# A change to a kernel

A Trainium2 kernel in raw Bass. Each change is traced through the code before it is run; then its result is given, and at the end why.

## The inputs

From the reference program:

~~~python
D_MODEL = 1024
BATCH = 1
SEQ = 1024
DEPTH = 1
D_MIX = D_MODEL
DIFF_WIDTH = D_MIX // 2
DIFF_HEADS = 4
DIFF_QK_DIM = 64
DIFF_V_DIM = DIFF_WIDTH // DIFF_HEADS
NSA_WIDTH = D_MIX - DIFF_WIDTH
NSA_HEADS = 8
NSA_HEAD_DIM = NSA_WIDTH // NSA_HEADS
NSA_KV_HEADS = 2
NSA_GROUP = NSA_HEADS // NSA_KV_HEADS
CMP_BLOCK = 32
CMP_STRIDE = 16
CMP_HIDDEN = 256
SEL_BLOCK = 64
SEL_TOPK = 8
N_LOCAL_BLOCKS = 2
FORCE_BONUS = 1000.0
WINDOW = 512
Q_BLOCK = 128
SEL_Q_BLOCK = 32
RMS_EPS = 1e-6
NEG_BIG = -1e30
COL_DIFF_Q = DIFF_HEADS * 2 * DIFF_QK_DIM
COL_DIFF_K = DIFF_HEADS * 2 * DIFF_QK_DIM
COL_DIFF_V = DIFF_WIDTH
COL_DIFF_Z = DIFF_WIDTH
COL_NSA_Q = NSA_WIDTH
COL_NSA_KV = 6 * NSA_KV_HEADS * NSA_HEAD_DIM
COL_NSA_Z = NSA_WIDTH
COL_NSA_GATE = 3 * NSA_HEADS
IN_COLS = COL_DIFF_Q + COL_DIFF_K + COL_DIFF_V + COL_DIFF_Z + COL_NSA_Q + COL_NSA_KV + COL_NSA_Z + COL_NSA_GATE
D_SSM = D_MODEL
SSM_HEAD_DIM = 64
SSM_HEADS = D_SSM // SSM_HEAD_DIM
SSM_GROUPS = 2
def setup_inputs(seed=0):
    out = dict(first_inputs(seed))
    for name, value in second_inputs(seed + 1).items():
        if name != "x":
            out[name + "_2"] = value
    return out
def setup_inputs(seed=0):
    import zlib
    import numpy as np
    out = dict(_drawn_inputs(seed))
    spreads = {}
    factors = {'norm_g': 2.929,
     'diff_q_norm_g': 5.6,
     'diff_k_norm_g': 7.11,
     'diff_lambda_q1': 64.0,
     'diff_lambda_k2': 3.408,
     'diff_subln_g': 17.455,
     'nsa_q_norm_g': 8.0,
     'nsa_k_norm_g': 8.0,
     'cmp_pos': 4.133,
     'cmp_b1': 8.0,
     'conv_b_2': 105.2,
     'd_skip_2': 200.0,
     'attn_sink_2': 62.125,
     'norm_mix_pre_2': 6.099,
     'a_log_2': 3.181,
     'ssm_norm_2': 29.694,
     'norm_mix_post_2': 22.71,
     'norm_mlp_pre_2': 22.489,
     'norm_mlp_post_2': 26.641}
    for name, (base, spread) in spreads.items():
        noise = np.random.default_rng([zlib.crc32(name.encode()), seed]).standard_normal(out[name].shape)
        drawn = base * np.exp(spread * noise) if base else spread * noise
        out[name] = __import__('jax').numpy.asarray(drawn.astype(out[name].dtype))
    for name, factor in factors.items():
        out[name] = (out[name] * factor).astype(out[name].dtype)
    return out
~~~

## The kernel

This version passes the check below. Parts that the changes do not touch are left out, as marked.

~~~python
import math
from contextlib import ExitStack
import concourse.bass as bass
from concourse import mybir
F32 = mybir.dt.float32
F32R = mybir.dt.float32r
BF16 = mybir.dt.bfloat16
I32 = mybir.dt.int32
ALU = mybir.AluOpType
ACT = mybir.ActivationFunctionType
AX_X = mybir.AxisListType.X
P = 128
SEQ = 1024
DM = 1024
NT = SEQ // P
KT = DM // P
EPS = 1e-6
MASKED = -1e30
# ... lines 19 to 24 left out
HD = 64
CMP_BLOCK, CMP_STRIDE, CMP_HIDDEN = 32, 16, 256
N_CMP = (SEQ - CMP_BLOCK) // CMP_STRIDE + 1
SEL_BLOCK = 64
N_SEL = SEQ // SEL_BLOCK
WINDOW = 512
# ... lines 31 to 33 left out
SSM_HEADS = 16
# ... lines 35 to 37 left out
ATT_HEADS = 16
ATT_KV = 4
WIN2 = 128
C_Z, C_XBC, C_DT, C_Q, C_K, C_V = 0, 1024, 2560, 2592, 3616, 3872
# ... lines 42 to 51 left out
    def at(self, name, kb, shape, dtype):
        self.n += 1
        return self.nc.alloc_sbuf_tensor_at(f"{name}_{self.n}", shape, dtype,
                                            offset=ARENA + CONST_KB * KB + int(kb * KB))
# ... lines 56 to 65 left out
class Chain:
    def __init__(self, eng, sem):
        self.eng, self.sem, self.n = eng, sem, 0
    def link(self, ins):
        ins.then_inc(self.sem, 1)
        self.n += 1
        self.eng.wait_ge(self.sem, self.n)
def f32(ap):
    return ap.bitcast(F32)
def constants_stage(nc, sem, mem, a, S):
    C = {}
# ... lines 77 to 79 left out
    mem.kept = mem.const_at
# ... lines 81 to 86 left out
    pool_s, dve_s = sem("const_pool"), sem("const_dve")
    S["gain1"] = sem("gain1")
    with nc.Block() as block:
        @block.sync
        def _(sp):
            sp.dma_start(C["gain"][:], a["norm_g"][0].partition_broadcast(P)).then_inc(S["gain1"], 16)
        @block.gpsimd
        def _(pool):
            ch = Chain(pool, pool_s)
            nc.gpsimd.iota(it[:], pattern=[[1, SEQ]], base=-(SEQ - P), channel_multiplier=-1).then_inc(pool_s, 1)
            nc.gpsimd.iota(itw[:], pattern=[[1, WINDOW + P]], base=-WINDOW, channel_multiplier=-1).then_inc(pool_s, 1)
# ... lines 98 to 103 left out
            ch.link(nc.gpsimd.affine_select(out=one16[:], in_=one16[:], compare_op=ALU.is_ge, fill=0.0,
                                            base=0, pattern=[[1, SEQ]], channel_multiplier=-SEL_BLOCK))
            ch.link(nc.gpsimd.affine_select(out=one16[:], in_=one16[:], compare_op=ALU.is_ge, fill=0.0,
                                            base=SEL_BLOCK - 1, pattern=[[-1, SEQ]], channel_multiplier=SEL_BLOCK))
            ch.link(nc.gpsimd.tensor_copy(C["blk1"][:], one16[:]))
            pool.wait_ge(dve_s, 2)
            ch.link(nc.gpsimd.affine_select(out=C["dist"][:], in_=C["dist"][:], compare_op=ALU.is_ge, fill=MASKED,
                                            base=SEQ - P, pattern=[[-1, SEQ]], channel_multiplier=1))
            ch.link(nc.gpsimd.affine_select(out=C["wdist"][:], in_=C["wdist"][:], compare_op=ALU.is_ge, fill=MASKED,
                                            base=WINDOW, pattern=[[-1, WINDOW + P]], channel_multiplier=1))
            ch.link(nc.gpsimd.affine_select(out=C["wdist"][:], in_=C["wdist"][:], compare_op=ALU.is_gt, fill=MASKED,
                                            base=0, pattern=[[1, WINDOW + P]], channel_multiplier=-1))
        @block.vector
        def _(dve):
            dve.wait_ge(pool_s, 2)
            nc.vector.tensor_copy(C["dist"][:], it[:]).then_inc(dve_s, 1)
# ... lines 120 to 126 stand in the diff
    with nc.Block() as block:
        if load:
            @block.sync
            def _(sp):
                load(sp)
        @block.vector
        def _(dve):
            ch = Chain(dve, dve_chain)
            def lo(t):
# ... lines 136 to 142 stand in the diff
                                            ALU.subtract).then_inc(lo_done, 1)
            for t in range(NT):
                if t >= 2:
                    dve.wait_ge(tr_ready, (t - 1) * halves)
                prep(dve, ch, t, rowbuf[t % 2]).then_inc(rows_ready, 1)
# ... lines 148 to 151 left out
        def _(pe):
            for t in range(NT):
                pe.wait_ge(rows_ready, t + 1)
                for h in range(halves):
                    u = t * halves + h
                    if u >= 8:
                        pe.wait_ge(lo_done, u - 7)
                    for i in range(4):
                        k = 4 * h + i
                        last = nc.tensor.transpose(psum[u % 8][:, i * P:(i + 1) * P],
                                                   rowbuf[t % 2][:, k * P:(k + 1) * P], ident[:])
                    last.then_inc(tr_ready, 1)
        @block.scalar
        def _(act):
            if act_prep:
# ... lines 167 to 177 stand in the diff
        self.act, self.dve, self.frees, self.k_needs = act, dve, frees, k_needs
        self.n_acc = NT if rows else 2 * (ncols // P)
def gemm_stage(nc, sem, name, mem, ring_kb, jobs, psum, pool_jobs=None):
    RAW, RING = 3, 3
    raw = [mem.at(f"{name}raw{i}", ring_kb + 2 * i, [P, 512], F32) for i in range(RAW)]
# ... lines 183 to 187 left out
    act_out, dve_out = sem(name + "_act_out"), sem(name + "_dve_out")
# ... lines 189 to 200 left out
    table = {w: {} for w in ("act", "dve")}
# ... lines 202 to 207 left out
    def wait_step_used(eng, n):
# ... lines 209 to 217 left out
        def _(sp):
            for n, (j, k) in enumerate(steps):
                if n >= RAW:
                    sp.wait_ge(lo_ready, n - RAW + 1)
                for view, c0 in jobs[j].w:
                    src = view(k)
                    dst = c0(raw[n % RAW]) if callable(c0) else raw[n % RAW][:, c0:c0 + src.shape[1]]
                    sp.dma_start(dst, src).then_inc(w_in[n % RAW], 16)
        if pool_jobs:
            @block.gpsimd
            def _(pool):
                pool_jobs(pool, act_out, dve_out, table)
# ... lines 230 to 302 left out
class Take:
    def __init__(self, run, on=lambda a: True):
        self.run, self.on = run, on
def even(a):
    return a % 2 == 0
# ... lines 308 to 313 left out
def w_view(w, col, n):
    return lambda k: w[k * P:(k + 1) * P, col:col + n]
# ... lines 316 to 331 left out
    in_s, pool_s, dve_s, act_s = sem("p1_in"), sem("p1_pool"), sem("p1_dve"), sem("p1_act")
    with nc.Block() as block:
        @block.sync
        def _(sp):
            for n, i in names:
                sp.dma_start(raw[:, i, :], a[n][0].partition_broadcast(P)).then_inc(in_s, 16)
            for i in range(3):
                sp.dma_start(raw[:, 3 + i, :], a["nsa_k_norm_g"][0, i].partition_broadcast(P)).then_inc(in_s, 16)
            for i, n in enumerate(("q1", "k1", "q2", "k2")):
                sp.dma_start(raw[:, 6 + i, :], a["diff_lambda_" + n][0].partition_broadcast(P)).then_inc(in_s, 16)
            sp.dma_start(C["subln"][:], a["diff_subln_g"][0].partition_broadcast(P)).then_inc(in_s, 16)
# ... lines 343 to 389 left out
        def _(act):
            act.wait_ge(dve_s, 20)
            nc.scalar.activation(C["lam"][:, 2:4], C["lam"][:, 0:2], ACT.Exp).then_inc(act_s, 1)
# ... lines 393 to 407 left out
    col = [sum(i.nm for i in items[:n]) for n in range(len(items))]
    banks, bank_end = [], []
    for s, (t, n) in enumerate(seq):
        it = items[n]
        blocks = [(m, hl) for hl in range(2 if it.key else 1) for m in range(it.nm)]
# ... lines 413 to 420 left out
        s, blocks = banks[b]
# ... lines 422 to 449 left out
            def evacuate(s):
                for b in range(bank_end[s - 1] if s else 0, bank_end[s]):
                    if b % 2 == 0:
                        act.wait_ge(tr_ready, b + 1)
                        for cols, dst, k in dests(b):
                            nc.scalar.activation(dst, psum[b % 8][:, cols].rearrange("p (m q) -> p m q", m=k),
                                                 ACT.Copy).then_inc(act_ev, 1)
# ... lines 457 to 503 left out
            def evacuate(s):
                for b in range(bank_end[s - 1] if s else 0, bank_end[s]):
                    if b % 2 == 1:
                        dve.wait_ge(tr_ready, b + 1)
                        for cols, dst, k in dests(b):
                            nc.vector.tensor_copy(dst, psum[b % 8][:, cols].rearrange("p (m q) -> p m q", m=k))\
                                .then_inc(dve_ev, 1)
# ... lines 511 to 540 left out
    w2 = mem.at("cw2", 142, [P, 2, 2, HD], F32)
# ... lines 542 to 553 left out
    aev, dev, h_s, hid_s = sem("c_aev"), sem("c_dev"), sem("c_h"), sem("c_hid")
# ... lines 555 to 557 left out
        src = psum[t % 4][p0:p0 + 64, :].rearrange("p (x v q) -> p x v q", x=2, v=2)
# ... lines 559 to 571 left out
        def _(pool):
            for x in range(2):
                for j in range(2):
                    nc.gpsimd.memset(hid[x][j][:], 0.0).then_inc(zero_s, 1)
            nc.gpsimd.memset(vbd[:], 0.0).then_inc(zero_s, 1)
            nc.gpsimd.memset(ones[:], 1.0).then_inc(zero_s, 1)
# ... lines 578 to 695 left out
    s_ready, e_in, e_out, p_ready = sem("cm_s"), sem("cm_ein"), sem("cm_eout"), sem("cm_p")
    t_ready, pT_ready, o_ready, chain = sem("cm_t"), sem("cm_pT"), sem("cm_o"), sem("cm_chain")
    sel_ready, selt_ready, selt_done, o_done = sem("cm_sel"), sem("cm_selt"), sem("cm_seltd"), sem("cm_od")
# ... lines 699 to 701 left out
        def _(pool):
            nc.gpsimd.memset(imp[:], 0.0).then_inc(one, 1)
# ... lines 704 to 722 left out
                    last = nc.tensor.transpose(psum[2][:, b * P:(b + 1) * P], p2[:, b, :], C["ident"][:])
# ... lines 724 to 742 left out
        def _(act):
            for t in range(NT):
                act.wait_ge(e_in, t + 1)
                nc.scalar.activation(sc[t % B][:], sc[t % B][:], ACT.Exp).then_inc(e_out, 1)
                act.wait_ge(t_ready, t + 1)
                nc.scalar.activation(pT[:], psum[2][:].rearrange("p (b q) -> p b q", b=4), ACT.Copy)\
                    .then_inc(pT_ready, 1)
# ... lines 750 to 811 left out
class Unit:
    def __init__(self, t, q, k_hi, k_lo, k0, table, scale, v, dv, sel, coef, out, add,
                 k1=None, sink=None, out_free=None, out_col=0):
        self.sink, self.out_free = sink, out_free
        self.out_col = out_col
        self.t, self.q, self.k_hi, self.k_lo, self.k0, self.table, self.scale = t, q, k_hi, k_lo, k0, table, scale
        self.v, self.dv, self.sel, self.coef, self.out, self.add = v, dv, sel, coef, out, add
        self.n = ((t + 1 if k1 is None else k1) - k0) * P
        self.kt = self.n // P
def attention_stage(nc, sem, name, mem, C, units, maps, psum2, psum, x_kb, pt_kb, stat_kb, store=None,
                    width=SEQ, slots=4, ahead=2, lag=1):
    XR = slots
    x = [mem.at(f"{name}x", x_kb + width / 256 * i, [P, width], F32) for i in range(XR)]
    pt = [mem.at(f"{name}pt", pt_kb + 2 * i, [P, 4, P], F32) for i in range(4)]
    st = mem.at(f"{name}st", stat_kb, [P, 16, 8], F32)
    s_ready, m_ready, e_ready = sem(name + "_s"), sem(name + "_m"), sem(name + "_e")
    p_ready, t_ready, aev, dev = sem(name + "_p"), sem(name + "_t"), sem(name + "_aev"), sem(name + "_dev")
    o_ready, o_done, chain = sem(name + "_o"), sem(name + "_od"), sem(name + "_chain")
# ... lines 830 to 838 left out
    bank, freed, user, b = [], [], {}, 0
# ... lines 840 to 845 left out
        user.update((m, s) for m in mine)
# ... lines 847 to 859 left out
    def evacuate(eng, c, copy, done):
        _, k, n = chunks[c]
        eng.wait_ge(t_ready, c + 1)
        if c >= 4:
            eng.wait_ge(o_ready, chunks[c - 4][0] + 1)
        copy(pt[c % 4][:, 0:n, :], psum[4 + c % 2][:, 0:n * P].rearrange("p (k q) -> p k q", k=n))\
            .then_inc(done, 1)
# ... lines 867 to 869 left out
            def _(sp):
                store(sp, o_done)
# ... lines 872 to 921 left out
            def copy(dst, src):
                return nc.scalar.activation(dst, src, ACT.Copy)
# ... lines 924 to 1008 left out
    rowbuf = [mem.at(f"{name}rb", kb + 4 * i, [P, DM], F32) for i in range(2)]
# ... lines 1010 to 1028 left out
    transposed_stage(nc, sem, name, C["ident"], DM, t_hi, t_lo, rowbuf, prep, psum, load=load, act_prep=act_prep)
# ... lines 1030 to 1049 left out
    psum = [big[:, 512 * i:512 * (i + 1)] for i in range(8)]
# ... lines 1051 to 1059 left out
    hT = [mem.at("hT", 89 + 32 * i, [P, KT, SEQ], F32R) for i in range(2)]
# ... lines 1061 to 1072 left out
    take_z, pool_jobs = silu_store(nc, "g1", sem, zst, {3: 0, 6: 512}, scr_z, None)
# ... lines 1074 to 1127 left out
    units = []
# ... lines 1129 to 1137 left out
    mT = [mem.at("mT", 89 + 32 * i, [P, KT, SEQ], F32R) for i in range(2)]
    zt = [mem.at("zt", 8 * i, [P, DM], F32) for i in range(2)]
    rowbuf = [mem.at("mrow", 73 + 4 * i, [P, DM], F32) for i in range(2)]
# ... lines 1141 to 1194 left out
def params2_stage(nc, sem, mem, a, C, x1_out):
    mem.const_at = mem.kept
# ... lines 1197 to 1211 left out
    in_s, pool_s, act_s, dve_s = sem("p2_in"), sem("p2_pool"), sem("p2_act"), sem("p2_dve")
    with nc.Block() as block:
# ... lines 1214 to 1227 left out
        def _(pool):
# ... lines 1229 to 1233 left out
            for name, fill in (("tri", 0.0), ("trineg", MASKED)):
                for d, sign in ((0, 1), (1, -1)):
                    ch.link(nc.gpsimd.affine_select(out=C[name][:, d, :], in_=C[name][:, d, :], compare_op=ALU.is_ge,
                                                    fill=fill, base=0, pattern=[[sign, P]], channel_multiplier=-sign))
            for d, row in ((0, P - 1), (1, 0)):
                ch.link(nc.gpsimd.affine_select(out=C["edge"][:, d, :], in_=C["edge"][:, d, :],
                                                compare_op=ALU.is_equal, fill=0.0, base=-row, pattern=[[0, P]],
                                                channel_multiplier=1))
            for half in range(2):
                ch.link(nc.gpsimd.affine_select(out=hot[:], in_=hot[:], compare_op=ALU.not_equal, fill=1.0,
                                                base=-SSM_HEADS * half, pattern=[[-1, SSM_HEADS], [0, P]],
                                                channel_multiplier=1))
        @block.scalar
        def _(act):
            act.wait_ge(in_s, 16 * 11)
            nc.scalar.activation(C["nA"][:], C["nA"][:], ACT.Exp).then_inc(act_s, 1)
        @block.vector
        def _(dve):
            dve.wait_ge(act_s, 1)
            nc.vector.tensor_scalar(C["nA"][:], C["nA"][:], -1.0, None, ALU.mult).then_inc(dve_s, 1)
            dve.wait_ge(pool_s, 12)
# ... lines 1255 to 1290 stand in the diff
    diag = mem.at("cdiag", kb + 12, [P, XBC_TILES - ND, CONV, P], F32)
    acc_s, acc_taken, chain = sem("cv_acc"), sem("cv_acc_taken"), sem("cv_chain")
    diag_s, pe_s, pe_taken = sem("cv_diag"), sem("cv_pe"), sem("cv_pe_taken")
    with nc.Block() as block:
        @block.vector
        def _(dve):
            nc.vector.memset(xraw[:, :, 0:2], 0.0).then_inc(chain, 1)
            nc.vector.memset(xraw[:, :, SEQ + 2:SEQ + 4], 0.0).then_inc(chain, 1)
            dve.wait_ge(chain, 2)
            n = 2
            for j0 in range(0, ND, 2):
# ... lines 1302 to 1360 left out
    aev, dev, cb = sem("sp_aev"), sem("sp_dev"), sem("sp_cb")
# ... lines 1362 to 1474 left out
    r_ready, e_ready, g_ready = sem("sd_r"), sem("sd_e"), sem("sd_g")
# ... lines 1476 to 1560 left out
    x_ready, s_ready, st_ready, o_ready, y_done, chain = (sem("ss_x"), sem("ss_s"), sem("ss_st"), sem("ss_o"),
                                                          sem("ss_y"), sem("ss_chain"))
# ... lines 1563 to 1629 left out
def post_stage(nc, sem, name, mem, C, rows, gain_dram, res_dram, out_dram, kb, stored, wait_stored=True):
    R = 4
# ... lines 1632 to 1635 left out
    sq_s, root_s, done, chain = sem(name + "_sq"), sem(name + "_root"), sem(name + "_done"), sem(name + "_chain")
    with nc.Block() as block:
        @block.sync
        def _(sp):
            sp.dma_start(C["gain2"][:], gain_dram.partition_broadcast(P)).then_inc(g_in, 16)
            for t in range(NT):
                if t >= R:
                    sp.wait_ge(done, t - R + 1)
                sp.dma_start(res[t % R][:], res_dram[t * P:(t + 1) * P, :]).then_inc(r_in[t % R], 16)
        @block.scalar
        def _(act):
            for t in range(NT):
                if t:
                    act.wait_ge(sq_s, t)
                nc.scalar.activation(junk[:], rows[:, t, :], ACT.Square, accum_out=stat[:, 0, t:t + 1]).then_inc(sq_s, 1)
# ... lines 1651 to 1653 left out
            for t in range(NT):
                act.wait_ge(done, t + 1)
                act.dma_start(out_dram[t * P:(t + 1) * P, :], rows[:, t, :]).then_inc(stored, 16)
# ... lines 1657 to 1659 left out
        def _(dve):
            ch = Chain(dve, chain)
            dve.wait_ge(root_s, 1)
            ch.link(nc.vector.reciprocal(stat[:, 2, :], stat[:, 1, :]))
            dve.wait_ge(g_in, 16)
            for t in range(NT):
                ch.link(nc.vector.scalar_tensor_tensor(out=rows[:, t, :], in0=rows[:, t, :],
                                                       scalar=stat[:, 2, t:t + 1], in1=C["gain2"][:],
# ... lines 1668 to 1674 stand in the diff
    none = lambda eng, t: None
# ... lines 1676 to 1688 stand in the diff
                                                                              ALU.mult), odd),
                   frees=lambda acc: "act" if even(acc) else "dve")
    k_views = [(lambda k: w[k * P:(k + 1) * P, C_K:C_K + 256].rearrange("p (g d) -> p g d", g=ATT_KV),
                lambda raw, c=c: raw[:, :].rearrange("p (g c d) -> p g c d", g=ATT_KV, c=2)[:, :, c, :])
               for c in range(2)]
    def v_act(e, ch, t, ps, _):
# ... lines 1695 to 1728 stand in the diff
    z_job = lambda j, col: Job(hT, KT, [(w_view(w, col, 512), 0)], 512, True, act=take_z(j), frees=lambda t: "act")
    gemm_stage(nc, sem, "g3", mem, 153,
               [cols_job(lambda j: xraw[:, j, 2:2 + SEQ], 4 * i, C_XBC + 512 * i, 1.0) for i in range(3)]
               + [z_job(3, C_Z), z_job(4, C_Z + 512)], psum, pool_jobs=pool_jobs)
    xT = mem.at("xT", 89, [P, XBC_TILES, SEQ], F32)
    conv_stage(nc, sem, mem, C, xraw, xT, [big[:, 1024 * i:1024 * (i + 1)] for i in range(4)], 137)
    y = mem.at("y", 0, [P, NT, DM], F32)
    Brow = mem.at("Brow", 32, [P, NT, 2 * STATE], F32)
    CBT = mem.at("CBT", 40, [P, NT, SSM_GROUPS, P], F32)
    X = mem.at("Xrow", 48, [P, NT, DM], F32)
    V = {"big": big}
# ... lines 1740 to 1742 left out
    scan_prep_stage(nc, sem, mem, C, dt_raw, xT, X, Brow, CBT, V, psum, 145)
    xskip = mem.at("xskip", 89, [P, NT, DM], F32)
    scan_diag_stage(nc, sem, mem, C, X, CBT, V, y, xskip, psum, 145)
    scan_state_stage(nc, sem, mem, C, X, Brow, xT, V, y, psum, 145, 161)
# ... lines 1747 to 1751 left out
    with nc.Block() as block:
        @block.sync
        def _(sp):
            sp.dma_start(C["gain"][:], a["ssm_norm_2"][0].partition_broadcast(P)).then_inc(g_in, 16)
            for t in range(NT):
                if t >= 4:
                    sp.wait_ge(gated, t - 3)
                sp.dma_start(zt[t % 4][:], scr_z[t * P:(t + 1) * P, :]).then_inc(z_in[t % 4], 16)
            sp.wait_ge(g_in, 16)
        @block.vector
        def _(dve):
            for t in range(NT):
                dve.wait_ge(z_in[t % 4], 16 * (t // 4 + 1))
                nc.vector.tensor_tensor(y[:, t, :], y[:, t, :], zt[t % 4][:], ALU.mult).then_inc(gated, 1)
        @block.scalar
        def _(act):
            for t in range(NT):
# ... lines 1769 to 1771 left out
                nc.scalar.activation(junk[:], y[:, t, :], ACT.Square, accum_out=stat[:, 0, t:t + 1]).then_inc(sq_s, 1)
            act.wait_ge(sq_s, NT)
            nc.scalar.activation(stat[:, 1, :], stat[:, 0, :], ACT.Sqrt, scale=1.0 / DM, bias=C["eps"][:])\
                .then_inc(root_s, 1)
    mT = [mem.at("m2T", 57 + 64 * i, [P, 2 * KT, SEQ], F32R) for i in range(2)]
    rowbuf = [mem.at("m2rb", 32 + 4 * i, [P, DM], F32) for i in range(2)]
    stat2 = mem.at("ystat2", 40, [P, NT], F32)
    cp = sem("yg_cp")
    with nc.Block() as block:
        @block.vector
        def _(dve):
            nc.vector.reciprocal(stat2[:], stat[:, 1, :]).then_inc(cp, 1)
# ... lines 1784 to 1799 stand in the diff
               [Job(mT, 2 * KT, [(w_view(wo, c * 512, 512), 0)], 512, True,
                    **copy_rows(nc, lambda t, c=c: mix[:, t, c * 512:(c + 1) * 512])) for c in range(2)], psum)
    x2_out = sem("x2_out", pool_dma=True)
    post_stage(nc, sem, "p3", mem, C, mix, a["norm_mix_post_2"][0], x1_dram, x2_dram, 60, x2_out, wait_stored=False)
    end_part(nc, used)
    hT = [mem.at("h3T", 57 + 32 * i, [P, KT, SEQ], F32R) for i in range(2)]
# ... lines 1806 to 1809 left out
    def gain_loaded(eng, t):
        if t == 0:
            eng.wait_ge(g_in2, 16)
    norm_transposed(nc, sem, "n3", mem, C, lambda t: mix[:, t, :], hT[0], hT[1], psum, 121, load_gain, gain_loaded)
# ... lines 1814 to 1819 left out
    def up_job(g, half):
# ... lines 1821 to 1823 left out
        def run_act(act, ch, acc, ps, ctx):
            j, act_out, dve_out, table = ctx
            i = first + acc
            if i >= 3:
                pj, pa = (j, acc - 3) if acc >= 3 else (up_jobs[up_jobs.index(j) - 1], acc + 5)
                act.wait_ge(dve_out, table["dve"][pj, pa])
# ... lines 1830 to 1843 left out
        rows = wd[g * 1024:(g + 1) * 1024, :]
# ... lines 1845 to 1859 left out
    post_stage(nc, sem, "p4", mem, C, yo, a["norm_mlp_post_2"][0], x2_dram, out[0], 60, S["out"])
def semaphores(nc, used):
    def sem(name, pool_dma=False):
        s = nc.alloc_semaphore(name)
        if not pool_dma:
            used.append(s)
        return s
    return sem
def end_part(nc, used):
    with nc.Block() as block:
        @block.sync
        def _(sp):
            for s in used:
                sp.sem_clear(s)
    for s in used:
        nc.release_semaphore(s)
    used.clear()
def build(nc, a, out):
    mem = Mem(nc)
    S = {}
    used = []
    S["out"] = nc.alloc_semaphore("out_stored")
    sem = semaphores(nc, used)
    with ExitStack() as ctx:
        big_t = ctx.enter_context(nc.psum_tensor("banks", [P, 4096], F32))
# ... lines 1885 to 1897 stand in the diff
        "d_skip_2", "ssm_norm_2", "attn_sink_2", "w_out_2", "norm_mix_post_2", "norm_mlp_pre_2", "w_up_2",
        "w_down_2", "norm_mlp_post_2"]
def kernel(**inputs):
    import numpy as _np
    import concourse.bacc as _bacc
# ... lines 1903 to 1913 left out
~~~

## The check

Each version is built for the chip and then run in the instruction-level simulator with its race detector on. The run must end, and the outputs must be finite and agree with the reference within bounds. A version can fail by a data race, a semaphore race, a deadlock, NaN or inf, wrong values, a read of memory that it has not written, or a refusal by the build. The simulator fills memory that was never written with NaN and refuses most reads of bytes that still belong to an earlier tile.

## Change 1, to the kernel above

~~~diff
--- before.py
+++ after.py
@@ -120,7 +120,7 @@
             nc.vector.tensor_copy(C["wdist"][:], itw[:]).then_inc(dve_s, 1)
     return C
 def transposed_stage(nc, sem, name, ident, n_cols, t_hi, t_lo, rowbuf, prep, psum, load=None, act_prep=None,
-                     k0=0):
+                     act_after=None, pool_work=None):
     halves = n_cols // 512
     rows_ready, tr_ready = sem(name + "_rows"), sem(name + "_tr")
     hi_done, lo_done, dve_chain = sem(name + "_hi"), sem(name + "_lo"), sem(name + "_chain")
@@ -136,7 +136,7 @@
                 for h in range(halves):
                     u = t * halves + h
                     dve.wait_ge(hi_done, u + 1)
-                    k = k0 + 4 * h
+                    k = 4 * h
                     nc.vector.tensor_tensor(t_lo[:, k:k + 4, t * P:(t + 1) * P],
                                             psum[u % 8][:].rearrange("p (k q) -> p k q", k=4),
                                             f32(t_hi[:, k:k + 4, t * P:(t + 1) * P]),
@@ -167,11 +167,17 @@
                 act_prep(act)
             for u in range(NT * halves):
                 t, h = divmod(u, halves)
-                k = k0 + 4 * h
+                k = 4 * h
                 act.wait_ge(tr_ready, u + 1)
                 nc.scalar.activation(t_hi[:, k:k + 4, t * P:(t + 1) * P],
                                      psum[u % 8][:].rearrange("p (k q) -> p k q", k=4),
                                      ACT.Copy).then_inc(hi_done, 1)
+                if act_after and h == halves - 1:
+                    act_after(act, t)
+        if pool_work:
+            @block.gpsimd
+            def _(pool):
+                pool_work(pool)
 class Job:
     def __init__(self, A, nk, w, ncols, rows, act=None, dve=None, frees=None, k_needs=None):
         self.A, self.nk, self.w, self.ncols, self.rows = A, nk, w, ncols, rows
@@ -1255,36 +1261,261 @@
             nc.vector.tensor_copy(C["hot"][:], hot[:]).then_inc(dve_s, 1)
             nc.vector.tensor_copy(C["identr"][:], C["ident"][:]).then_inc(dve_s, 1)
             nc.vector.tensor_copy(C["trinegr"][:], C["trineg"][:]).then_inc(dve_s, 1)
-def window2_tables(nc, sem, mem, kb, tmp_kb):
+def slope2(h):
+    return 2.0 ** (-8.0 * (h + 1) / ATT_HEADS)
+def window2_tables(nc, sem, mem, tab_kb, small_kb, tmp_kb):
     n = 3 * P
-    tab = mem.at("wtab", kb, [P, ATT_HEADS, n], F32)
+    T = {"tab": mem.at("wtab", tab_kb, [P, n], BF16), "nsink": mem.at("wnsink", small_kb, [P, ATT_HEADS], F32),
+         "qscale": mem.at("wqscale", small_kb + 0.0625, [P, ATT_HEADS // 2], F32)}
     ramp = mem.at("wramp", tmp_kb, [P, n], I32)
-    base = mem.at("wbase", tmp_kb + 2, [P, n], F32)
-    neg = mem.at("wneg", tmp_kb + 4, [P, n], F32)
-    pool_s, dve_s = sem("wt_pool"), sem("wt_dve")
+    base = mem.at("wbase", tmp_kb + 1.5, [P, n], F32)
+    neg = mem.at("wneg", tmp_kb + 3, [P, n], F32)
+    T["ready"] = sem("wt_chain")
+    def build(pool, sink):
+        ch = Chain(pool, T["ready"])
+        for j in range(ATT_HEADS // 2):
+            for half in range(2):
+                ch.link(nc.gpsimd.memset(T["qscale"][64 * half:64 * half + 64, j:j + 1],
+                                         0.125 / slope2(2 * j + half)))
+        ch.link(nc.gpsimd.iota(ramp[:], pattern=[[1, n]], base=-P, channel_multiplier=-1))
+        ch.link(nc.gpsimd.tensor_copy(base[:], ramp[:]))
+        ch.link(nc.gpsimd.tensor_scalar(neg[:], base[:], -1.0, None, ALU.mult))
+        ch.link(nc.gpsimd.affine_select(out=base[:], in_=base[:], compare_op=ALU.is_ge, fill=0.0,
+                                        base=P, pattern=[[-1, n]], channel_multiplier=1))
+        ch.link(nc.gpsimd.affine_select(out=neg[:], in_=neg[:], compare_op=ALU.is_ge, fill=0.0,
+                                        base=-P, pattern=[[1, n]], channel_multiplier=-1))
+        ch.link(nc.gpsimd.tensor_tensor(base[:], base[:], neg[:], ALU.add))
+        ch.link(nc.gpsimd.affine_select(out=base[:], in_=base[:], compare_op=ALU.is_ge, fill=MASKED,
+                                        base=0, pattern=[[1, n]], channel_multiplier=-1))
+        ch.link(nc.gpsimd.affine_select(out=base[:], in_=base[:], compare_op=ALU.is_ge, fill=MASKED,
+                                        base=2 * P, pattern=[[-1, n]], channel_multiplier=1))
+        ch.link(nc.gpsimd.tensor_copy(T["tab"][:], base[:]))
+        ch.link(nc.gpsimd.tensor_scalar(T["nsink"][:], sink, -1.0, None, ALU.mult))
+    T["build"] = build
+    return T
+def window2_stage(nc, sem, mem, ident, qT, k_hi, k_lo, v2, T, q_kb, x_kb, pt_kb, y_kb, st_kb, psum, scr_yT):
+    X, AHEAD, LAG, PT, Y, R = 12, 2, 2, 4, 4, 8
+    G = ATT_HEADS // 4
+    NG = NT * G
+    tab, nsink = T["tab"], T["nsink"]
+    qs = [mem.at("w2qs", q_kb + 8 * i, [P, ATT_HEADS, P], F32R) for i in range(2)]
+    x = [mem.at("w2x", x_kb + 1.5 * i, [P, 3 * P], F32) for i in range(X)]
+    pt = [mem.at("w2pt", pt_kb + 2 * i, [P, 4, P], F32) for i in range(PT)]
+    yt = [mem.at("w2yt", y_kb + i, [P, 2, P], F32) for i in range(Y)]
+    low = mem.at("w2low", st_kb, [P, R, 4], F32)
+    tot = mem.at("w2tot", st_kb + 0.125, [P, R, 4], F32)
+    sk = mem.at("w2sk", st_kb + 0.25, [P, R, 2, 4], F32)
+    q_hi, q_lo = sem("w2_qhi"), sem("w2_qlo")
+    s_ready, m_ready, e_ready, p_ready = sem("w2_s"), sem("w2_m"), sem("w2_e"), sem("w2_p")
+    d_ready, k_ready, sum_ready = sem("w2_d"), sem("w2_k"), sem("w2_sum")
+    t_ready, aev, dev, v_ready = sem("w2_t"), sem("w2_aev"), sem("w2_dev"), sem("w2_v")
+    o_act, o_dve = sem("w2_oact"), sem("w2_odve")
+    y_st = [sem(f"w2_yst{i}") for i in range(Y)]
+    def keys(w):
+        t = w // G
+        return max(0, t - 1), min(NT, t + 2)
+    def width(w):
+        k0, k1 = keys(w)
+        return (k1 - k0) * P
+    blocks = [(w, k) for w in range(NG) for k in range(*keys(w))]
+    end = [sum(width(v) // P for v in range(w + 1)) for w in range(NG)]
+    def of_group(w):
+        return range(end[w - 1] if w else 0, end[w])
+    def on_act(c):
+        return c % 3 == 0
+    def taken(c):
+        return sum(1 for b in range(c + 1) if on_act(b) == on_act(c))
+    def wait_copied(eng, c):
+        eng.wait_ge(aev if on_act(c) else dev, taken(c))
+    def evacuate(eng, c, copy, done):
+        eng.wait_ge(t_ready, c + 1)
+        if c >= PT:
+            eng.wait_ge(v_ready, c - PT + 1)
+        copy(pt[c % PT][:], psum[4 + c % 2][:].rearrange("p (h q) -> p h q", h=4)).then_inc(done, 1)
+    def half(h, other=0):
+        at = 64 * ((h + other) % 2)
+        return slice(at, at + 64)
+    def out_place(w, odd_heads):
+        rows = slice(64 * odd_heads, 64 * odd_heads + 64)
+        return yt[w % Y][rows, :, :], \
+            psum[6 + w % 2][half(w), :].rearrange("p (i c q) -> p i c q", c=2, q=P)[:, :, odd_heads, :]
     with nc.Block() as block:
+        @block.sync
+        def _(sp):
+            for w in range(NG):
+                t, g = divmod(w, G)
+                sp.wait_ge(o_act, w + 1)
+                sp.wait_ge(o_dve, w + 1)
+                sp.dma_start(scr_yT[:, 2 * g:2 * g + 2, t * P:(t + 1) * P], yt[w % Y][:]).then_inc(y_st[w % Y], 16)
+            for i in range(Y):
+                sp.wait_ge(y_st[i], 16 * NG // Y)
+        @block.tensor
+        def _(pe):
+            def score(w, i):
+                t, g = divmod(w, G)
+                u = 4 * w + i
+                k0, k1 = keys(w)
+                cols = slice(k0 * P, k1 * P)
+                if g == 0 and i == 0:
+                    pe.wait_ge(q_lo, 2 * (t + 1))
+                if u >= 4:
+                    pe.wait_ge(m_ready, u - 3)
+                out = psum[i][:, 0:width(w)]
+                nc.tensor.matmul(out, qs[t % 2][:, 4 * g + i, :], k_hi[:, g, cols], start=True, stop=False)
+                nc.tensor.matmul(out, qs[t % 2][:, 4 * g + i, :], k_lo[:, g, cols], start=False, stop=True)\
+                    .then_inc(s_ready, 1)
+            def transposes(c):
+                w, k = blocks[c]
+                j = k - keys(w)[0]
+                if j == 0:
+                    pe.wait_ge(p_ready, 4 * w + 4)
+                if c >= 2:
+                    wait_copied(pe, c - 2)
+                for i in range(4):
+                    last = nc.tensor.transpose(psum[4 + c % 2][:, i * P:(i + 1) * P],
+                                               x[(4 * w + i) % X][:, j * P:(j + 1) * P], ident[:])
+                last.then_inc(t_ready, 1)
+            def values(c):
+                w, k = blocks[c]
+                k0, k1 = keys(w)
+                wait_copied(pe, c)
+                if k == k0 and w >= 2:
+                    pe.wait_ge(o_act, w - 1)
+                    pe.wait_ge(o_dve, w - 1)
+                nc.tensor.matmul(psum[6 + w % 2][:, :],
+                                 v2[:, k, w % G // 2 * 2 * HD:(w % G // 2 + 1) * 2 * HD],
+                                 pt[c % PT][:].rearrange("p h q -> p (h q)"),
+                                 start=(k == k0), stop=(k == k1 - 1)).then_inc(v_ready, 1)
+            for w in range(AHEAD):
+                for i in range(4):
+                    score(w, i)
+            for w in range(NG):
+                todo = list(of_group(w))
+                for i in range(4):
+                    if w + AHEAD < NG:
+                        score(w + AHEAD, i)
+                    if i >= 1 and i <= len(todo):
+                        c = todo[i - 1]
+                        transposes(c)
+                        if c >= LAG:
+                            values(c - LAG)
+            for c in range(end[-1] - LAG, end[-1]):
+                values(c)
+        @block.scalar
+        def _(act):
+            def queries_hi(t):
+                if t >= 2:
+                    act.wait_ge(s_ready, ATT_HEADS * (t - 1))
+                for h in range(2):
+                    nc.scalar.activation(qs[t % 2][half(h), h:ATT_HEADS:2, :], qT[half(h), :, t * P:(t + 1) * P],
+                                         ACT.Copy).then_inc(q_hi, 1)
+            def exponent(w, i):
+                u = 4 * w + i
+                act.wait_ge(m_ready, u + 1)
+                if i == 0 and w >= R:
+                    act.wait_ge(p_ready, 4 * (w - R) + 4)
+                nc.scalar.activation(x[u % X][:, 0:width(w)], x[u % X][:, 0:width(w)], ACT.Exp, scale=-1.0,
+                                     bias=low[:, w % R, i:i + 1], accum_out=tot[:, w % R, i:i + 1])\
+                    .then_inc(e_ready, 1)
+                if i == 3:
+                    act.wait_ge(d_ready, w + 1)
+                    nc.scalar.activation(sk[:, w % R, 1, :], sk[:, w % R, 0, :], ACT.Exp).then_inc(k_ready, 1)
+            def output(w):
+                act.wait_ge(v_ready, end[w])
+                if w >= Y:
+                    act.wait_ge(y_st[w % Y], 16 * (w // Y))
+                nc.scalar.activation(*out_place(w, 0), ACT.Copy).then_inc(o_act, 1)
+            queries_hi(0)
+            for w in range(AHEAD):
+                for i in range(4):
+                    exponent(w, i)
+            for w in range(NG):
+                if w % G == 0 and w // G + 1 < NT:
+                    queries_hi(w // G + 1)
+                todo = list(of_group(w))
+                for i in range(4):
+                    if w + AHEAD < NG:
+                        exponent(w + AHEAD, i)
+                    if i >= 1 and i <= len(todo) and on_act(todo[i - 1]):
+                        evacuate(act, todo[i - 1], lambda d, s: nc.scalar.activation(d, s, ACT.Copy), aev)
+                    if i == 3 and w >= 1:
+                        output(w - 1)
+            output(NG - 1)
         @block.gpsimd
         def _(pool):
-            nc.gpsimd.iota(ramp[:], pattern=[[1, n]], base=-P, channel_multiplier=-1).then_inc(pool_s, 1)
-            ch = Chain(pool, pool_s)
-            ch.n = 1
-            pool.wait_ge(dve_s, 3)
-            ch.link(nc.gpsimd.affine_select(out=base[:], in_=base[:], compare_op=ALU.is_ge, fill=MASKED,
-                                            base=0, pattern=[[1, n]], channel_multiplier=-1))
-            ch.link(nc.gpsimd.affine_select(out=base[:], in_=base[:], compare_op=ALU.is_ge, fill=MASKED,
-                                            base=2 * P, pattern=[[-1, n]], channel_multiplier=1))
+            def queries_lo(t):
+                pool.wait_ge(q_hi, 2 * t + 2)
+                if t >= 2:
+                    pool.wait_ge(p_ready, 4 * G * (t - 1))
+                for h in range(2):
+                    pool.wait_ge(q_lo, 2 * t + h)
+                    nc.gpsimd.tensor_tensor(qs[t % 2][half(h, 1), h:ATT_HEADS:2, :], qT[half(h), :, t * P:(t + 1) * P],
+                                            f32(qs[t % 2][half(h), h:ATT_HEADS:2, :]), ALU.subtract).then_inc(q_lo, 1)
+            for w in range(NG):
+                if w % G == 0 and w // G + 1 < NT:
+                    queries_lo(w // G + 1)
+                if w % G == 0 and w // G + 1 < NT:
+                    pool.wait_ge(q_lo, 2 * (w // G + 1) + 2)
+                pool.wait_ge(sum_ready, 2 * w + 2)
+                for i in range(4):
+                    u = 4 * w + i
+                    nc.gpsimd.tensor_scalar(x[u % X][:, 0:width(w)], x[u % X][:, 0:width(w)], tot[:, w % R, i:i + 1],
+                                            None, ALU.mult).then_inc(p_ready, 1)
         @block.vector
         def _(dve):
-            ch = Chain(dve, dve_s)
-            dve.wait_ge(pool_s, 1)
-            ch.link(nc.vector.tensor_copy(base[:], ramp[:]))
-            ch.link(nc.vector.tensor_scalar(neg[:], base[:], -1.0, None, ALU.mult))
-            ch.link(nc.vector.tensor_tensor(base[:], base[:], neg[:], ALU.min))
-            dve.wait_ge(pool_s, 3)
-            for h in range(ATT_HEADS):
-                nc.vector.tensor_scalar(tab[:, h, :], base[:], 2.0 ** (-8.0 * (h + 1) / ATT_HEADS), None,
-                                        ALU.mult).then_inc(dve_s, 1)
-    return tab
+            def bias_max(w, i):
+                t, g = divmod(w, G)
+                u = 4 * w + i
+                k0, k1 = keys(w)
+                dve.wait_ge(s_ready, u + 1)
+                if u >= X and i == 0:
+                    dve.wait_ge(t_ready, end[w - X // 4])
+                if w >= R and i == 0:
+                    dve.wait_ge(e_ready, 4 * (w - R) + 4)
+                nc.vector.tensor_tensor_reduce(out=x[u % X][:, 0:width(w)], in0=psum[i][:, 0:width(w)],
+                                               in1=tab[:, (k0 - t + 1) * P:(k1 - t + 1) * P],
+                                               scale=-slope2(4 * g + i), scalar=nsink[:, 4 * g + i:4 * g + i + 1],
+                                               op0=ALU.add, op1=ALU.min,
+                                               accum_out=low[:, w % R, i:i + 1]).then_inc(m_ready, 1)
+                if i == 3:
+                    dve.wait_ge(m_ready, u + 1)
+                    if w >= R:
+                        dve.wait_ge(k_ready, w - R + 1)
+                    nc.vector.tensor_tensor(sk[:, w % R, 0, :], low[:, w % R, :], nsink[:, 4 * g:4 * g + 4],
+                                            ALU.subtract).then_inc(d_ready, 1)
+            def sums(w):
+                dve.wait_ge(k_ready, w + 1)
+                dve.wait_ge(e_ready, 4 * w + 4)
+                nc.vector.tensor_tensor(tot[:, w % R, :], tot[:, w % R, :], sk[:, w % R, 1, :], ALU.add)\
+                    .then_inc(sum_ready, 1)
+                dve.wait_ge(sum_ready, 2 * w + 1)
+                nc.vector.reciprocal(tot[:, w % R, :], tot[:, w % R, :]).then_inc(sum_ready, 1)
+            def output(w):
+                dve.wait_ge(v_ready, end[w])
+                if w >= Y:
+                    dve.wait_ge(y_st[w % Y], 16 * (w // Y))
+                nc.vector.tensor_copy(*out_place(w, 1)).then_inc(o_dve, 1)
+            dve.wait_ge(q_hi, 2)
+            for h in range(2):
+                nc.vector.tensor_tensor(qs[0][half(h, 1), h:ATT_HEADS:2, :], qT[half(h), :, 0:P],
+                                        f32(qs[0][half(h), h:ATT_HEADS:2, :]), ALU.subtract).then_inc(q_lo, 1)
+            for w in range(AHEAD):
+                for i in range(4):
+                    bias_max(w, i)
+                    if w >= 1 and i == 1:
+                        sums(w - 1)
+            for w in range(NG):
+                todo = list(of_group(w))
+                for i in range(4):
+                    if w + AHEAD < NG:
+                        bias_max(w + AHEAD, i)
+                    if i == 1 and w + AHEAD - 1 < NG:
+                        sums(w + AHEAD - 1)
+                    if i >= 1 and i <= len(todo) and not on_act(todo[i - 1]):
+                        evacuate(dve, todo[i - 1], nc.vector.tensor_copy, dev)
+                    if i == 3 and w >= 1:
+                        output(w - 1)
+            output(NG - 1)
 def conv_stage(nc, sem, mem, C, xraw, xT, psum2, kb):
     ND = 7
     acc = [mem.at("cacc", kb + 4 * i, [P, SEQ], F32) for i in range(3)]
@@ -1668,7 +1899,7 @@
                                                        op0=ALU.mult, op1=ALU.mult))
                 dve.wait_ge(r_in[t % R], 16 * (t // R + 1))
                 nc.vector.tensor_tensor(rows[:, t, :], rows[:, t, :], res[t % R][:], ALU.add).then_inc(done, 1)
-def second_block(nc, sem, mem, a, C, S, big, x1, x1_dram, scr_z, scr_y, x2_dram, out, used):
+def second_block(nc, sem, mem, a, C, S, big, x1, x1_dram, scr_z, scr_yT, x2_dram, out, used):
     psum = [big[:, 512 * i:512 * (i + 1)] for i in range(8)]
     params2_stage(nc, sem, mem, a, C, S["x1_out"])
     hT = [mem.at("h2T", 89 + 32 * i, [P, KT, SEQ], F32R) for i in range(2)]
@@ -1676,13 +1907,33 @@
     norm_transposed(nc, sem, "n2", mem, C, lambda t: x1[:, t, :], hT[0], hT[1], psum, 57, None, none)
     w = a["w_in_2"][0]
     qT = mem.at("q2T", 0, [P, ATT_HEADS // 2, SEQ], F32)
-    kT = mem.at("k2T", 32, [P, ATT_KV, SEQ], F32)
-    v2 = mem.at("v2", 48, [P, NT, ATT_KV * HD], F32)
-    dt_raw = mem.at("dt_raw", 184, [P, NT, 2 * SSM_HEADS], F32)
-    def cols_job(dst, j0, col, scale, wv=None):
+    kT = [mem.at("k2T", 32 + 16 * i, [P, ATT_KV, SEQ], F32R) for i in range(2)]
+    v2 = mem.at("v2", 64, [P, NT, ATT_KV * HD], F32)
+    dt_raw = mem.at("dt_raw", 88, [P, NT, 2 * SSM_HEADS], F32)
+    T = window2_tables(nc, sem, mem, 183, 183.75, 171)
+    qscale = T["qscale"]
+    def q_place(acc, j0):
+        return qT[:, j0 + acc // 2, (acc % 2) * 512:(acc % 2 + 1) * 512]
+    def q_job(j0, col):
+        def q_act(act, ch, acc, ps, _):
+            act.wait_ge(T["ready"], ATT_HEADS)
+            return nc.scalar.activation(q_place(acc, j0), ps[:, :], ACT.Copy,
+                                        scale=qscale[:, j0 + acc // 2:j0 + acc // 2 + 1])
+        def q_dve(dve, ch, acc, ps, _):
+            dve.wait_ge(T["ready"], ATT_HEADS)
+            return nc.vector.tensor_scalar(q_place(acc, j0), ps[:, :], qscale[:, j0 + acc // 2:j0 + acc // 2 + 1],
+                                           None, ALU.mult)
+        return Job(hT, KT, [(w_view(w, col, 512), 0)], 512, False,
+                   act=Take(q_act, even), dve=Take(q_dve, odd),
+                   frees=lambda acc: "act" if even(acc) else "dve")
+    def k_place(i, acc):
+        return kT[i][:, acc // 2, (acc % 2) * 512:(acc % 2 + 1) * 512]
+    def k_lo(e, ch, acc, ps, _):
+        return nc.vector.tensor_tensor(k_place(1, acc), ps[:, :], f32(k_place(0, acc)), ALU.subtract)
+    def cols_job(dst, j0, col, scale):
         def place(acc):
             return dst(j0 + acc // 2)[:, (acc % 2) * 512:(acc % 2 + 1) * 512]
-        return Job(hT, KT, wv or [(w_view(w, col, 512), 0)], 512, False,
+        return Job(hT, KT, [(w_view(w, col, 512), 0)], 512, False,
                    act=Take(lambda e, ch, acc, ps, _: nc.scalar.activation(place(acc), ps[:, :], ACT.Copy, scale=scale),
                             even),
                    dve=Take(lambda e, ch, acc, ps, _: nc.vector.tensor_scalar(place(acc), ps[:, :], scale, None,
@@ -1695,34 +1946,14 @@
         ch.link(nc.scalar.activation(v2[:, t, :], ps[:, 0:256], ACT.Copy))
         return nc.scalar.activation(dt_raw[:, t, :], ps[:, 256:288], ACT.Copy)
     gemm_stage(nc, sem, "g2", mem, 153,
-               [cols_job(lambda j: qT[:, j, :], 0, C_Q, 0.125), cols_job(lambda j: qT[:, j, :], 4, C_Q + 512, 0.125),
-                cols_job(lambda j: kT[:, j, :], 0, None, 1.0, k_views),
+               [q_job(0, C_Q), q_job(4, C_Q + 512),
+                Job(hT, KT, k_views, 512, False,
+                    act=Take(lambda e, ch, acc, ps, _: nc.scalar.activation(k_place(0, acc), ps[:, :], ACT.Copy)),
+                    dve=Take(k_lo), frees=lambda acc: "dve"),
                 Job(hT, KT, [(w_view(w, C_V, 256), 0), (w_view(w, C_DT, 32), 256)], 288, True, act=Take(v_act),
-                    frees=lambda t: "act")], psum)
-    tab = window2_tables(nc, sem, mem, 56, 153)
-    yt = [mem.at("yt", 171 + 4 * i, [P, DM], F32) for i in range(2)]
-    y_st = [sem(f"y_st{i}") for i in range(2)]
-    def free(t, h):
-        return (lambda dve: dve.wait_ge(y_st[t % 2], 16 * (t // 2))) if h == 0 and t >= 2 else None
-    units = []
-    for t in range(NT):
-        k0, k1 = max(0, t - 1), min(NT, t + 2)
-        for h in range(ATT_HEADS):
-            half = slice(64 * (h % 2), 64 * (h % 2) + 64)
-            units.append(Unit(t, lambda i, h=h, t=t, half=half: qT[half, h // 2, t * P:(t + 1) * P],
-                              lambda i, keys, h=h, half=half: kT[half, h // 4, keys], None, k0,
-                              tab[:, h, (k0 - t + 1) * P:(k1 - t + 1) * P], 1.0,
-                              lambda k, h=h: v2[:, k, (h // 8) * 2 * HD:(h // 8 + 1) * 2 * HD], 2 * HD, None, None,
-                              yt[t % 2][:, h * HD:(h + 1) * HD], False, k1=k1, sink=C["sink"][:, h:h + 1],
-                              out_free=free(t, h), out_col=h // 4 % 2 * HD))
-    def store(sp, o_done):
-        for t in range(NT):
-            sp.wait_ge(o_done, ATT_HEADS * (t + 1))
-            sp.dma_start(scr_y[t * P:(t + 1) * P, :], yt[t % 2][:]).then_inc(y_st[t % 2], 16)
-        for i in range(2):
-            sp.wait_ge(y_st[i], 16 * NT // 2)
-    attention_stage(nc, sem, "w2", mem, C, units, 1, [big[:, 0:1024], big[:, 1024:2048]], psum, 80, 153, 167,
-                    store=store, width=3 * P, slots=6, ahead=4, lag=2)
+                    frees=lambda t: "act")], psum,
+               pool_jobs=lambda pool, act_out, dve_out, table: T["build"](pool, C["sink"][:]))
+    window2_stage(nc, sem, mem, C["ident"], qT, kT[0], kT[1], v2, T, 72, 153, 171, 179, 184, psum, scr_yT)
     xraw = mem.at("xraw", 0, [P, XBC_TILES, SEQ + 4], F32)
     zst = [mem.at("z2st", 171 + 2 * i, [P, 512], F32) for i in range(4)]
     take_z, pool_jobs = silu_store(nc, "g3", sem, zst, {3: 0, 4: 512}, scr_z, None)
@@ -1784,16 +2015,24 @@
     def prep_y(dve, ch, t, row):
         return nc.vector.scalar_tensor_tensor(out=row[:], in0=y[:, t, :], scalar=stat2[:, t:t + 1], in1=C["gain"][:],
                                               op0=ALU.mult, op1=ALU.mult)
-    transposed_stage(nc, sem, "m2", C["ident"], DM, mT[0], mT[1], rowbuf, prep_y, psum)
-    yl = [mem.at("yl", 4 * i, [P, DM], F32) for i in range(NT)]
-    y_in = [sem(f"yl_in{t}") for t in range(NT)]
+    YL = 4
+    yl = [mem.at("yl", 41 + 4 * i, [P, SEQ], F32) for i in range(YL)]
+    y_in, yl_hi, yl_lo = [sem(f"yl_in{i}") for i in range(YL)], sem("yl_hi"), sem("yl_lo")
     def load_y(sp):
-        for t in range(NT):
-            sp.dma_start(yl[t][:], scr_y[t * P:(t + 1) * P, :]).then_inc(y_in[t], 16)
-    def prep_a(dve, ch, t, row):
-        dve.wait_ge(y_in[t], 16)
-        return nc.vector.tensor_copy(row[:], yl[t][:])
-    transposed_stage(nc, sem, "m3", C["ident"], DM, mT[0], mT[1], rowbuf, prep_a, psum, load=load_y, k0=KT)
+        for k in range(KT):
+            if k >= YL:
+                sp.wait_ge(yl_lo, k - YL + 1)
+            sp.dma_start(yl[k % YL][:], scr_yT[:, k, :]).then_inc(y_in[k % YL], 16)
+    def y_high(act, k):
+        act.wait_ge(y_in[k % YL], 16 * (k // YL + 1))
+        nc.scalar.activation(mT[0][:, KT + k, :], yl[k % YL][:], ACT.Copy).then_inc(yl_hi, 1)
+    def y_low(pool):
+        for k in range(KT):
+            pool.wait_ge(yl_hi, k + 1)
+            nc.gpsimd.tensor_tensor(mT[1][:, KT + k, :], yl[k % YL][:], f32(mT[0][:, KT + k, :]),
+                                    ALU.subtract).then_inc(yl_lo, 1)
+    transposed_stage(nc, sem, "m2", C["ident"], DM, mT[0], mT[1], rowbuf, prep_y, psum, load=load_y, act_after=y_high,
+                     pool_work=y_low)
     mix = mem.at("mix", 18, [P, NT, DM], F32)
     wo = a["w_out_2"][0]
     gemm_stage(nc, sem, "g4", mem, 0,
@@ -1885,13 +2124,13 @@
         big = big_t[:, :]
         x1_dram = nc.dram_tensor("x1_scratch", (SEQ, DM), F32, kind="Internal").ap()
         scr_z = nc.dram_tensor("z_scratch", (SEQ, DM), F32, kind="Internal").ap()
-        scr_y = nc.dram_tensor("y_scratch", (SEQ, DM), F32, kind="Internal").ap()
+        scr_yT = nc.dram_tensor("yT_scratch", (P, KT, SEQ), F32, kind="Internal").ap()
         x2_dram = nc.dram_tensor("x2_scratch", (SEQ, DM), F32, kind="Internal").ap()
         C = constants_stage(nc, sem, mem, a, S)
         params1_stage(nc, sem, mem, a, C)
         x1 = first_block(nc, sem, mem, a, C, S, big, x1_dram, scr_z)
         end_part(nc, used)
-        second_block(nc, sem, mem, a, C, S, big, x1, x1_dram, scr_z, scr_y, x2_dram, out, used)
+        second_block(nc, sem, mem, a, C, S, big, x1, x1_dram, scr_z, scr_yT, x2_dram, out, used)
 _INS = ["x", "norm_g", "w_in", "diff_q_norm_g", "diff_k_norm_g", "diff_lambda_q1", "diff_lambda_k1",
         "diff_lambda_q2", "diff_lambda_k2", "diff_subln_g", "nsa_q_norm_g", "nsa_k_norm_g", "cmp_pos", "cmp_w1",
         "cmp_b1", "cmp_w2", "w_out", "norm_mix_pre_2", "w_in_2", "conv_w_2", "conv_b_2", "dt_bias_2", "a_log_2",
~~~

### Trace

1. Hunks in order.
- `transposed_stage`: `k0` goes; `act_after` (ACT, after each t) and `pool_work` (Pool) are added.
- `window2_tables`: one BF16 table [P,384], `nsink`, `qscale`, built on Pool under `wt_chain`.
- `window2_stage`: new attention over PSUM banks 0-7, buffers `qs`, `x`, `pt`, `yt`, `low`, `tot`, `sk` and about twenty semaphores.
- `second_block`: `kT` becomes an F32R hi/lo pair, `v2` moves to 64 and `dt_raw` to 88; Q and K jobs are new; `scr_yT` replaces `scr_y`.
- `m2`/`m3`: the second transpose becomes loads into `yl`, split by ACT and Pool into `mT[..][:, KT + k, :]`.
- `build`: DRAM scratch is (P, KT, SEQ).

2. `transposed_stage`, its use in `m2`: ACT calls `y_high(act, t)` for t=0..7, and KT=8, so every upper tile is written. For k=4, SP waits `yl_lo` >= 1, so Pool has finished yl[0], and Pool had waited `yl_hi` >= 1. `y_in[0]` then reaches 32, matching `16 * (k // YL + 1)`. Each slot has one DMA in flight. `yl` takes 41..57; `rowbuf` 32..40, `stat2` starts at 40, `mT` starts at 57. No cycle: ACT k=4 needs the SP load, which needs Pool k=0, which needs ACT k=0.

3. Table arithmetic. `ramp` is d = j - 128 - p. The first select keeps d <= 0, the second keeps -d for d >= 0; their sum is -|d|. The last two mask d < -128 and d > 128. Integers to 128 are exact in BF16. The 16 memsets bring `T["ready"]` to 16 = `ATT_HEADS`, which `q_act` and `q_dve` await before reading `qscale`. The remaining ten links finish inside the g2 Block, ahead of the `window2_stage` Block.

4. Placement of new buffers. `x` is 12 × 1.5 = 18 KB, 153..171; `pt` 171..179; `yt` 179..183; `tab` 768 B to 183.75; `nsink` 64 B, `qscale` 32 B; `low`, `tot`, `sk` 184..184.5. The old `dt_raw` reached 185. `qs` is 72..88, `dt_raw` 88..89, `kT` 32..64, `v2` 64..72, `hT` from 89. The temporaries are 171..175.5 while g2 runs; the ring tiles in lines 183 to 187 are left out, as are the scan's extra buffers near line 1740. No printed tile overlaps.

5. K job: ACT writes `k_place(0, acc)`, DVE reads it in `k_lo` and the context is ignored. Who orders them? `k_lo` has no wait of its own. `frees=lambda acc: "dve"` makes sense only if DVE follows ACT on the accumulator. The body that would impose this is in lines 230 to 302, left out. This stays open, neither proved nor refuted.

6. Scores. `qs` head h holds q_hi in `half(h)` and q_lo in the other half; `k_views` duplicates K into both halves. The two matmuls therefore give all four hi/lo products over 128 rows. All 16 heads and both halves are written: h=0 covers even heads, h=1 odd. Both inputs of the DVE subtraction start on the same partition. On Pool the output starts 64 partitions from the inputs. The Trainium skill says cores work on their native partitions and does not say whether a shifted output is refused.

7. `q_lo`: DVE posts 1, 2; Pool for t=1 waits 2, posts 3, waits 3, posts 4. PE for t=1 waits 4. Thus increments of two engines are ordered. Reuse at t=2: ACT waits `s_ready` >= 16; Pool waits `p_ready` >= 16, which follows sums, exponentials and scores of groups 0..3. For t=7 the value is 96, reached before Pool's w=24. Closed.

8. Softmax. With q scaled by 0.125/slope, `scale=-slope2` makes x = -(logit). The intended minimum seeded by `nsink` is -max(logit, sink), and `ACT.Exp, scale=-1.0, bias=low` gives the shifted exponential. A masked value is at least 1e30/256 in size, so its exponential is 0. `sk` is low - nsink = sink - max. `sums` adds it and inverts, with `sum_ready` 2w+1 awaited between. How the reduce consumes `scalar` is taken from its arguments; nothing printed defines it.

9. Slot reuse. For w=3, u=12, DVE waits `t_ready` >= end[0] before overwriting x[0..3], whose last readers are group 0's transposes. For w=8, `low` waits `e_ready` >= 4, ACT's `tot` waits `p_ready` >= 4, and `sk` waits `k_ready` >= 1. The earlier subtraction's read of `low` is ordered by `sums(0)`, which waited `k_ready`. Every reuse closes.

10. Deadlock by hand. Blocks per group are 2 at t=0, 3 in the middle, 2 at t=7. PE's prologue scores groups 0 and 1. Group 1's scores wait `m_ready` 1..4. DVE runs `sums(0)` after `bias_max(1,1)`; ACT can finish `exponent(0,3)` once `d_ready` >= 1. At main w=0, PE scores group 2, then waits `p_ready` >= 4, which Pool posts after `sum_ready` >= 2. At a middle w with three blocks, values reach index end[w]-3 = end[w-1], enough for `output(w-1)`. With two blocks they reach end[w-1]-1, so `v_ready` is exactly end[w-1]. At the end PE adds the last LAG values before `output(31)`. Bias, sums and evacuations on DVE follow PE's order. No cycle.

11. `pt` and PSUM. Chunk c reuses pt after `v_ready` >= c-3; banks 4/5 wait for the copy of c-2, counted per engine by `taken`. Score bank i waits `m_ready` u-3. For banks 6/7, PE at w=2 waits `o_act` and `o_dve` >= 1, so both readers of group 0 are done.

12. Question: may ACT's `out_place(w, 0)` and DVE's `out_place(w, 1)` read together? Both take `psum[6 + w % 2][half(w), :]`, different columns, same partitions, each after `v_ready` >= end[w], nothing between. The Trainium skill's page on PSUM says ScalarE and VectorE reading one bank and quadrant together collide even when both only read, and can return wrong data. As memory accesses they are two reads of unchanged bytes, so no ordinary data race; but on the chip this is a real hazard. Whether the check's detector counts read against read as a bank conflict is not shown.

13. Output layout: column (i c q) is head 4g+2i+c; `yt` rows 64c and tile 2g+i give feature 64·head + d, as w_out expects after KT. SP waits both counts, and each `y_st` ends at 128 = 16·32/4. DRAM is complete before `load_y`.

14. Weighing: index, count and space checks close. The riskiest new access is the unsynchronised ACT/DVE read of banks 6/7; PE's later writes are closed by `pe.wait_ge(o_dve, w - 1)` and its ACT twin, while the read pair stays a collision hazard. The unseen order between ACT and `k_lo` ranks beside it. Neither yields a proved failure, so a pass is forecast, with a data race or bank conflict as the main alternative.

Verdict before the run: it passes the check (chance of passing: 64 in 100).

### Result

The version failed with a data race.

~~~text
PsumBankConflict: PSUM bank conflict (core 0): Activation READ(banks) and the earlier DVE READ(banks) both use PSUM bank 6, partitions 0-31, and nothing orders them: the earlier instruction is DVE instruction #2051 and engine Activation is only synchronized with DVE instructions through #2050.
Prior Instruction I-16324 : DVE TensorCopy wait:S[w2_v]>=2 out=[dt.float32@w2yt_189_14294_set+16384:[[256, 64], [1, 256]]] in=[dt.float32@banks_set+3200:[[4096, 64], [256, 2], [1, 128]]]  update:S[w2_odve]++1
Current Instruction I-15551 : ACT Activation wait:S[w2_v]>=2 out=[dt.float32@w2yt_189_14294_set:[[256, 64], [1, 256]]] in=[dt.float32@banks_set+3072:[[4096, 64], [256, 2], [1, 128]], 0, 1, 0] func=ActivationFunctionType.Copy  update:S[w2_oact]++1
~~~

## Trying a fix

Step 12 found this: I-16324 is DVE's `out_place(w, 1)` and I-15551 ACT's `out_place(w, 0)`, both released by `w2_v` >= 2, group 0 in bank 6. Neither waits for the other. DVE must wait for `o_act` of its own group, which precedes each odd-head copy.

~~~diff
--- before.py
+++ after.py
@@ -1495,4 +1495,5 @@
                 if w >= Y:
                     dve.wait_ge(y_st[w % Y], 16 * (w // Y))
+                dve.wait_ge(o_act, w + 1)
                 nc.vector.tensor_copy(*out_place(w, 1)).then_inc(o_dve, 1)
             dve.wait_ge(q_hi, 2)
~~~

`o_act` reaches w + 1 only when ACT's read is complete, so each pair of output reads becomes ordered; PE already waits for both before reusing the bank. ACT's `output(w)` needs only DVE work that stands before DVE's `output(w)`, so no cycle arises, the last group included. No count or space total changes. The main risk is a later fault, in the `yl` loads or left-out tiles of `m2`, that this stop hid. Chance of passing: 88 in 100.

The patched version passed the check.

The run confirms that one wait on `o_act` orders the pair and that no later fault stops the check; the patched version was not run on a chip. The patch cures the fault: DVE's odd-head copy starts only after ACT's even-head copy of the same group. It gives up the overlap of those two copies. A wait on `o_dve` in ACT's `output` would be another place to mend.

## Why change 1 failed

The rule is on the Trainium skill's page on PSUM: two different engines may not access one bank × quadrant at once, even for two reads of disjoint columns. The result shows that the check applies it. Before the change `window2_stage` did not exist and the units went through `attention_stage`; the wait that `free` in `second_block` made for them was on `dve`, so one engine likely wrote `yt`, in left-out lines.

A chip's results could be harmed: the page measured overlapping ScalarE and VectorE reads there as `PSUM_COLLISION`, with mostly wrong data.

The trace in hindsight. Step 12 found the exact pair and cited the right rule, but left it open: "Whether the check's detector counts read against read as a bank conflict is not shown." It also wrote "no ordinary data race", which is true of the bytes but does not clear the bank. The printed code settled that the pair breaks the rule; that the check's detector counts it is shown only by the message.

Step 14 then forecast a pass on "Neither yields a proved failure", ranking the collision beside the unseen K order of step 5. The patched version keeps `k_lo` unchanged and passes, so that second suspicion was no fault the check could see.

Step 10 is loose: at w=0 PE issues only `score(2, 0)` and `score(2, 1)` before the first `transposes` waits for `p_ready`, not all of group 2. Of the deciding steps, 7 and 11 hold.

To carry over. When a change lets two of the engines TensorE, ScalarE and VectorE use one PSUM bank, for instance by splitting its evacuation between ScalarE and VectorE, check that no two instructions on different engines, reads included, meet in the same bank × 32-partition quadrant with nothing that orders them; disjoint columns do not help.
